# A change to a kernel

A Trainium2 kernel in raw Bass. Each change is traced through the code before it is run; then its result is given, and at the end why.

## The inputs

From the reference program:

~~~python
D_MODEL = 1024
BATCH = 1
SEQ = 512
DEPTH = 2
CTX_LEN = 256
GRID_W = 64
HEAD_DIM = 64
NA_HEADS = 6
NA_KR = 8
NA_KW = 16
NA_QB = 16
NA_SPAN = NA_QB + NA_KW
SWA_HEADS = 6
SWA_KV_HEADS = 2
SWA_WINDOW = 128
SWA_BLOCK = 128
FNET_GROUPS = 4
FNET_GROUP_DIM = 64
NA_WIDTH = NA_HEADS * HEAD_DIM
SWA_WIDTH = SWA_HEADS * HEAD_DIM
SWA_KV_WIDTH = SWA_KV_HEADS * HEAD_DIM
FNET_WIDTH = FNET_GROUPS * FNET_GROUP_DIM
D_MIX = NA_WIDTH + SWA_WIDTH + FNET_WIDTH
D_IN = 3 * NA_WIDTH + SWA_WIDTH + 2 * SWA_KV_WIDTH + FNET_WIDTH
IN_SPLITS = (NA_WIDTH, 2 * NA_WIDTH, 3 * NA_WIDTH, 3 * NA_WIDTH + SWA_WIDTH,
             3 * NA_WIDTH + SWA_WIDTH + SWA_KV_WIDTH, 3 * NA_WIDTH + SWA_WIDTH + 2 * SWA_KV_WIDTH)
D_FF = 256 * ((8 * D_MODEL // 3 + 255) // 256)
N_SUB = 3
N_MOD = 3 * N_SUB
MACARON_WEIGHT = 0.5
ROPE_BASE = 10000.0
RMS_EPS = 1e-6
NEG_INF = -1e30
CHUNK = 64
N_META = 16
EPS = 1e-6
N_EVEN = (DEPTH + 1) // 2
N_ODD = DEPTH // 2
CONV_W = 4
LRU_WIDTH = D_MODEL
def setup_inputs(seed=0):
    out = dict(first_inputs(seed))
    for name, value in second_inputs(seed + 1).items():
        if name != "x":
            out[name + "_2"] = value
    return out
def setup_inputs(seed=0):
    import zlib
    import numpy as np
    out = dict(_drawn_inputs(seed))
    spreads = {}
    factors = {'g_pre': 7.904,
     'g_post': 8.0,
     'na_rpb': 8.0,
     'swa_sink': 8.0,
     'lru_b_a_2': 25.487,
     'lru_b_x_2': 12.716,
     'ssd_d_2': 17.777,
     'odd_norm_2': 2.676,
     'ssd_conv_b_2': 3.334,
     'ssd_norm_2': 3.876}
    for name, (base, spread) in spreads.items():
        noise = np.random.default_rng([zlib.crc32(name.encode()), seed]).standard_normal(out[name].shape)
        drawn = base * np.exp(spread * noise) if base else spread * noise
        out[name] = __import__('jax').numpy.asarray(drawn.astype(out[name].dtype))
    for name, factor in factors.items():
        out[name] = (out[name] * factor).astype(out[name].dtype)
    return out
~~~

## The kernel

This version passes the check below. Parts that the changes do not touch are left out, as marked.

~~~python
from contextlib import ExitStack, contextmanager
import numpy as np
import concourse.bass as bass
from concourse import mybir
F32 = mybir.dt.float32
F32R = mybir.dt.float32r
ALU = mybir.AluOpType
ACT = mybir.ActivationFunctionType
AX_X = mybir.AxisListType.X
P = 128
D = 1024
DT = D // P
SEQ = 512
# ... lines 14 to 18 left out
DEPTH = 2
# ... lines 20 to 22 left out
S_PARTS = [(0, 2), (2, 4), (6, 4), (10, 4), (14, 4), (18, 4)]
S_UNITS = 4 + 4 * len(S_PARTS)
RUN = 4
RUNS = len(S_PARTS) - 1
PRODUCTS = 7 * RUN
N_MOD = 9
HD = 64
# ... lines 30 to 36 left out
NA_KEYS = [(0, 1), (0, 1, 2), (1, 2, 3), (2, 3)]
NA_TILES = [(0, 0), (0, 1), (1, 0), (1, 1), (1, 2), (3, 2), (3, 3)]
NA_BIAS = [0, 2, 2, 5]
SB_W = 1344
PRIME = 4
BF16 = mybir.dt.bfloat16
MOD_TILES = N_MOD * DT
MOD_FIRST = 2 * DT
MOD_DVE = 9
# ... lines 46 to 56 stand in the diff
        before = [[(m, p - 1)] if p else [] for m in (3, 4)]
        if p < RUN - 1:
            order += [(1, p)] + before[0] + [(7, p)] + before[1] + [(6, p), (2, p), (5, p)]
        else:
            order += [(1, p)] + before[0] + [(6, p)] + before[1] + [(5, p), (7, p), (3, p), (2, p), (4, p)]
    return order
ORDER = run_order()
AT = {mp: n for n, mp in enumerate(ORDER)}
PURE = {1: (0, 0), 2: (0, 1), 4: (1, 1)}
SUM_BANK = {3: 6, 6: 6, 5: 7, 7: 7}
def sum_step(m, p):
    return AT[m, p] - {5: 6, 6: 4, 7: 5 if p < RUN - 1 else 4, 3: 6}[m]
# ... lines 69 to 101 left out
def build(nc, xT, ctxT, metaT, const, masks, condb, condc, modw, wu, wg, rpb, rope, four, four_c, gatew, kept, out, stop=99):
    NU = wu.shape[0]
    BASE = 16512
    at = [BASE]
    def place(name, shape, dt, offset=None):
        size = 4 * int(np.prod(shape[1:]))
        if offset is None:
# ... lines 109 to 116 left out
    G4 = place("hidden_parts4", [P, 2, 4, T1], F32R, a_arena)
# ... lines 118 to 120 left out
    X12 = place("h_sums", [P, 2, 2, 4, T1 // 2], F32R, BASE)
    MOD0 = place("mod_first", [P, 4, D], F32, a_arena)
    MOD0B = place("mod_first_b", [P, 5, D], F32, a_arena + 49664)
    MODP = place("mod_first_k", [P, MOD_FIRST - MOD_DVE, DT, P], F32, BASE + DT * TOT * 4)
# ... lines 125 to 129 left out
    Y = place("y_tok", [P, T1 // P, D], F32)
    VB = place("normed", [P, DT, T1], F32, a_y)
# ... lines 132 to 141 left out
    TS = place("silu_gate", [P, 2, T1], F32, a_t + 6144)
    V = place("to_split", [P, 2, T1], F32, a_t)
# ... lines 144 to 150 left out
    MODW = place("mod_ring", [P, 2, D], F32, a_t + 12288)
    JUNK = place("mod_products", [P, D], BF16, a_t + 20480)
# ... lines 153 to 183 left out
    XS = place("ssd_x", [P, DT, T2], F32, a_arena + 16896)
    BC = place("ssd_bc", [P, 4, T2], F32, a_arena + 33792)
# ... lines 186 to 214 left out
    PS = nc.alloc_psum_tensor("psum", [P, 4, 1024], F32)
# ... lines 216 to 239 left out
    w_hi, w_split, unit_done = sem("w_hi"), sem("w_split"), sem("unit_done")
    silu_ready, psum_read = sem("silu_ready"), sem("psum_read")
    v_ready, v_hi, v_split = sem("v_ready"), sem("v_hi"), sem("v_split")
# ... lines 243 to 247 left out
    bank_done, bank_read = sem("y_bank_done"), sem("y_bank_read")
# ... lines 249 to 252 left out
    normed_ready, hsum_ready, hsum_hi, hsum_split = sem("normed_ready"), sem("h_sum_ready"), sem("h_sum_hi"), sem("h_sum_split")
# ... lines 254 to 298 left out
        for hi, (a, z) in enumerate(post):
# ... lines 300 to 312 left out
    for idx, sub in enumerate(subs):
# ... lines 314 to 366 left out
    def bank(b, w=SEQ, rows=P):
        return PSF[0:rows, b * SEQ:b * SEQ + w]
# ... lines 369 to 378 left out
    def normed(i, j):
        return VB[:, 4 * i:4 * i + 4, HT * j:HT * j + HT]
# ... lines 381 to 392 left out
    def sum_bank(m):
        return bank(SUM_BANK[m]).rearrange("p (k c) -> p k c", k=4)
# ... lines 395 to 402 left out
    def att_steps(sub):
        both = sub["T"] == T1
        steps = []
        for ot in range(6):
            na = ot < 3
            for t in range(6 if both else 4):
                st = dict(ot=ot, t=t, na=na, q=(ot if na else 6 + ot - 3), k=(3 + ot if na else 9),
                          vcol=[2 * ot * HD, 2 * ot * HD + HD] if na else [384, 384 + HD],
                          sink=None if na else ot - 3, first=t in (0, 4), last=t in (3, 5), end=t == (5 if both else 3),
# ... lines 412 to 416 left out
                st.update(tr=2 + (len(st["tt"]) == 5), tr0=sum(x["tr"] for x in steps))
# ... lines 418 to 423 left out
    with nc.Block() as block:
        @block.sync
        def _(sp):
            def mod_first(t):
                dst = mod0(t) if t < MOD_DVE else MODP[:, t - MOD_DVE].rearrange("p k m -> p (k m)")
                sp.dma_start(dst, modw[t]).then_inc(mod0_in[t], 16)
# ... lines 430 to 433 left out
            def pair_load(r):
                if r >= 3:
                    P_, unit = (r - 3) // 2, (r - 3) % 2
                    g, p = P_ // RUN, P_ % RUN
                    sp.wait_ge(wsum_ready, 4 * RUN * g + max(SUM_N[m, p] for m in ((7, 6, 3) if unit == 0 else (7, 5))))
                    sp.wait_ge(block_low_pure, 3 * RUN * g + max(LOW_PURE_N[m, p] for m in ((1, 2) if unit == 0 else (4,))))
# ... lines 440 to 451 left out
            def fast_loads(u, sub):
                fo, b = sub["fo"], sub["in"]
                first, out0, per_pair, per_out = MOD_PLAN[fo]
                tiles = iter(range(mod_first_of(fo), mod_first_of(fo + 1)))
                def mods(n):
                    for _, t in zip(range(n), tiles):
                        mod_load(t)
# ... lines 459 to 464 left out
                mods(first + 1)
                w_load(u + 2)
                w_load(u + 3)
                r = 2 * RUN * RUNS * fo
                end_r = r + 2 * RUN * RUNS
                w_load(u + 4)
                sp.wait_ge(unit_done, b["u"] + 3)
# ... lines 472 to 475 left out
                mods(out0)
                u += 6
                for g in range(RUNS):
                    for p in range(RUN):
# ... lines 480 to 482 left out
                                r += 1
                            if p == 0:
                                w_load(u + x)
                        mods(per_pair)
                    w_load(u + 2)
                    if g == RUNS - 1:
                        sp.wait_ge(product_done, PRODUCTS * RUNS * (fo + 1))
                        x_load(fo, 0, 2)
                    w_load(u + 3)
# ... lines 492 to 498 stand in the diff
            def x_load(fo, k0, k1):
                for k in range(k0, k1):
                    if fo:
                        sp.dma_start(XT[:, k], kept[:, k * TOT:(k + 1) * TOT]).then_inc(x_back, 16)
                    else:
                        sp.dma_start(XT[:, k, META:META + SEQ], xT[:, k]).then_inc(x_back, 16)
                        sp.dma_start(XT[:, k, META + SEQ:TOT], ctxT[:, k]).then_inc(x_back, 16)
                        sp.dma_start(XT[:, k, 0:META], metaT[:, k]).then_inc(x_back, 16)
            sp.dma_start(CBC[:].rearrange("p a n -> p (a n)"), condb).then_inc(cond_in, 16)
# ... lines 508 to 521 left out
            for idx, sub in enumerate(subs):
                if sub["fo"] is not None:
# ... lines 524 to 530 left out
        def _(pool):
            def low_part(u, s, i=0):
                pool.wait_ge(w_hi, u + 1)
                pool.tensor_tensor(SPL[:, s % 2, 1], RAW[:, s % 2], SPL[:, s % 2, 0].bitcast(F32),
                                   ALU.subtract).then_inc(w_split, 1)
# ... lines 536 to 543 left out
            for sub in subs:
                if sub["fo"] is None:
# ... lines 546 to 548 left out
                for x in range(2):
                    pool.wait_ge(w_hi, start + x + 3)
                    pool.tensor_tensor(W2[x][:, 1], RAW[:, x], W2[x][:, 0].bitcast(F32), ALU.subtract).then_inc(w_split, 1)
                low_parts(start + 4, 4)
                u = start + 8
                for g in range(RUNS):
# ... lines 555 to 558 left out
        def _(act):
            step = Chain(act, act_step)
            def high_part(u0, i, j):
                u = u0 + j
                if u >= n_units:
                    return
                act.wait_ge(raw_in[u % 2], (i * 2 + (u // 2 + 1)) * 16)
                if u >= 2:
                    act.wait_ge(unit_done, i * 4 + (u - 1))
                act.activation(SPL[:, u % 2, 0], RAW[:, u % 2], ACT.Copy).then_inc(w_hi, 1)
            def split_high(dst, src, e):
                act.wait_ge(v_ready, e + 1)
                act.activation(dst, src, ACT.Copy).then_inc(v_hi, 1)
            def squares(src, T, sq, wait=None):
                for m in range(DT):
# ... lines 574 to 576 left out
                    act.activation(SQ[:, m % 2, 0:T], src(m), ACT.Square).then_inc(sq_ready, 1)
            def root(pair, T, ready, count):
                n = T // P
                act.wait_ge(ready, count)
                ins = act.activation(ST[:, 1, 0:n], PS[:, pair % 4, 0:n], ACT.Sqrt, scale=1.0 / D, bias=col("eps"))
                if T % P:
                    ins = act.activation(ST[0:T % P, 1, n:n + 1], PS[0:T % P, pair % 4, n:n + 1], ACT.Sqrt, scale=1.0 / D,
                                         bias=col("eps", 0, 1, T % P))
                ins.then_inc(root_ready, 1)
            def entry_root(sub, hi):
                a, z = sub["halves"][hi]
# ... lines 588 to 590 left out
            def entry_squares(sub, before=None):
                for hi, (a, z) in enumerate(sub["halves"]):
                    for m in range(DT):
                        if before is not None:
                            act.wait_ge(resid_ready, before["xr"] + 8 * hi + m + 1)
                        act.activation(SQE[:, m, a:z], XT[:, m, META + a:META + z], ACT.Square).then_inc(esq_ready, 1)
                        if hi == 0 and m == DT - 1 and before is not None or hi == 1 and m == 2 and before is None:
                            entry_root(sub, 0)
            def pre_apply(sub, e0):
                l, s = sub["l"], sub["s"]
                for hi, (a, z) in enumerate(sub["halves"]):
                    for k in range(DT):
                        act.wait_ge(v_ready, e0 + 8 * hi + k + 1)
                        src = V[:, k % 2, a:z] if sub["fo"] is None else VB[:, k, a:z]
                        act.activation(H[:, 0, k, a:z], src, ACT.Identity, bias=mod_col(l, 3 * s, k, int(a >= SEQ))).then_inc(v_hi, 1)
                        if hi == 0 and k == 1:
                            entry_root(sub, 1)
            def ffn(sub, b):
                T = sub["T"]
                u, e, silu = b["u"], b["e"] + 16, b["silu"]
                for part, (f0, nf) in enumerate(F_PARTS):
                    with act.Fori(0, nf // 2) as i:
                        for j in range(4):
                            act.wait_ge(unit_done, i * 4 + (u + j + 1))
                            high_part(u, i, j + 2)
                            if j < 2:
                                act.wait_ge(v_ready, i * 2 + (e + j - 1))
                                act.activation(TS[:, j, 0:T], PS[:, (u + j) % 4, 0:T], ACT.Silu).then_inc(silu_ready, 1)
                            else:
                                split_high(G[:, 0, bass.ds(i * 2 + (j - 2), 1), 0:T].rearrange("p a t -> p (a t)"),
                                           V[:, j - 2, 0:T], i * 2 + (e + j - 2))
                    u += 2 * nf
                    e += nf
                    silu += nf
                    if part < len(F_PARTS) - 1:
                        out_units(u)
                    else:
                        last_out_units(sub, u)
                    u += 8
            def fast_ffn(sub, b):
                T, l, s, fo = sub["T"], sub["l"], sub["s"], sub["fo"]
                u, e = b["u"], b["e"] + 16
                if fo == 2:
                    act.wait_ge(product_done, PRODUCTS * RUNS * fo)
                    act.wait_ge(wsum_ready, 4 * RUN * RUNS * fo)
                    act.wait_ge(block_low_pure, 3 * RUN * RUNS * fo)
# ... lines 637 to 677 stand in the diff
                    if n < 4:
                        act.wait_ge(unit_done, u + 3 + n // 2)
                    else:
                        act.wait_ge(product_done, base + n - 3)
                    if m in PURE:
                        act.wait_ge(*raw_wait(g, p, PURE[m][0]))
                        src = raw_half(g, p, *PURE[m])
                    else:
                        act.wait_ge(wsum_ready, 4 * RUN * g + SUM_N[m, p])
                        src = sum_bank(m)
                    act.activation(w_block(n, 0), src, ACT.Copy).then_inc(block_hi, 1)
                def kept(n, dst, p, signal, free):
                    act.wait_ge(product_done, base + n + 1)
                    if free > 0:
                        act.wait_ge(signal, free)
                    act.activation(dst[:], bank(c_bank(p, "Q"), HT), ACT.Copy).then_inc(kept_ready, 1)
# ... lines 694 to 699 stand in the diff
                    if 1 <= q <= PRODUCTS:
                        m, p = ORDER[q - 1]
                        P_ = pair_of(g, p)
                        if m == 1:
                            kept(q - 1, KEPT_A, p, silu11_ready, P_)
                        if m == 6:
                            kept(q - 1, KEPT_B[p % 2], p, pair_v, 2 * P_ - 2)
                        if m == 5:
                            kept(q - 1, KEPT_D, p, pair_v, 2 * P_ - 1)
                        if m == 3:
                            act.wait_ge(product_done, base + q)
                            act.activation(TS[:, 0, HT:T1], bank(c_bank(p, "Q"), HT), ACT.Silu).then_inc(silu12_ready, 1)
                    for p in range(RUN):
                        P_ = pair_of(g, p)
                        if q == AT[2, p] + 2:
# ... lines 715 to 717 left out
                            act.activation(TS[:, 0, 0:HT], KEPT_A[:], ACT.Silu).then_inc(silu11_ready, 1)
                        if q == AT[4, p] + 3:
                            act.wait_ge(pair_v, 2 * P_ + 2)
                            act.activation(G4[:, 0, p], V[:, 0], ACT.Copy).then_inc(pair_hi, 1)
            def out_units(u):
                with act.Fori(0, 2) as i:
                    for j in range(4):
                        act.wait_ge(unit_done, i * 4 + (u + j + 1))
                        high_part(u, i, j + 2)
            def last_out_units(sub, u, J=4):
                T, b = sub["T"], sub["in"]
                ys, yb = b["ys"], sub["yb"]
                def y_square(t, a, z, part):
# ... lines 731 to 733 left out
                    act.activation(SQ[:, ys % 2, 0:z - a], Y[:, t, a:z], ACT.Square, accum_out=ST[:, part, t:t + 1]).then_inc(ysq_ready, 1)
                    ys += 1
                act.preload_act_table_set("sqrt_and_others")
                for j in range(2 * J - 1):
                    act.wait_ge(unit_done, u + j + 1)
                    high_part(u, 0, j + 2)
                    if j in ((4, 5) if J == 4 else (1,)):
                        for t in range((j - 4) * (T // 256), (j - 3) * (T // 256)) if J == 4 else range(T // P):
                            act.wait_ge(bank_read, yb + t + 1)
                            y_square(t, 0, SEQ, 0)
                for hi, (a, z) in enumerate(sub["post"]):
                    for t in range(a // P, z // P):
                        act.wait_ge(bank_read, yb + T // P + t + 1)
# ... lines 747 to 750 left out
                act.wait_ge(unit_done, u + 2 * J)
                high_part(u, 0, 2 * J + 1)
            def mix(sub, b):
# ... lines 754 to 761 left out
                for j in range(16):
                    act.wait_ge(unit_done, u + j + 1)
                    high_part(u, 0, j + 2)
                for r in range(4):
                    act.wait_ge(four_a_s, 4 * mx + r + 1)
                    act.activation(FA[:, r, 0:T], PS[:, r, 0:T], ACT.Copy).then_inc(four_ev, 1)
                for r in range(2):
                    split_high(H[:, 0, 6 + r, 0:T], V[:, r, 0:T], e + r)
# ... lines 770 to 779 left out
                for i in range(-1, N + 2):
                    if i + 1 < N:
# ... lines 782 to 786 left out
                        act.activation(SB[:, a % 3, :, 1 + w:1 + w + CTX], row2(PSF[:, 2 * SEQ:4 * SEQ])[:, :, 0:CTX], ACT.Copy,
                                       scale=QSCALE).then_inc(s_ctx, 1)
                    if 0 <= i < N:
                        st, a = steps[i], a0 + i
                        w = st["w"] + CTX
                        lo = 0 if st["sink"] is not None else 1
# ... lines 793 to 800 left out
                    if 0 <= i - 1 < N:
# ... lines 802 to 805 left out
                        for x in range(2):
                            act.wait_ge(s_tr, tr0 + st["tr0"] + x + 1)
                            act.activation(PT[:, x, 0:min(w, SEQ)], bank(4 + x, min(w, SEQ)), ACT.Copy).then_inc(s_trc, 1)
                        if st["tr"] == 3:
                            act.wait_ge(s_tr, tr0 + st["tr0"] + 3)
                            act.activation(PT[:, :, SEQ:SEQ + P], row2(bank(6, 2 * P)), ACT.Copy).then_inc(s_trc, 1)
# ... lines 812 to 816 left out
            def unit_steps(u, n):
                for j in range(n):
                    act.wait_ge(unit_done, u + j + 1)
                    high_part(u, 0, j + 2)
                    yield j
            def even_layer():
# ... lines 823 to 832 left out
                for j in unit_steps(u, 8):
                    if j >= 2:
                        act.wait_ge(conv_done, j - 1)
                    act.activation(pad_row(j), two(u + j), ACT.Copy).then_inc(pad_ready, 1)
                u += 8
                act.wait_ge(conv_done, 8)
                for g in range(4):
                    for t in range(2):
# ... lines 841 to 844 left out
                        for x, (dst, bias) in enumerate(((GR, "lru_ba"), (GI, "lru_bx"))):
                            act.activation(row2(dst[:, t]), twop(2 * (m % 2) + x), ACT.Sigmoid, bias=col(bias, m)).then_inc(gate_read, 1)
# ... lines 847 to 857 left out
                for j in unit_steps(u, 8):
                    act.wait_ge(v_ready, e + j - 1)
                    act.activation(row2(TG[:, j % 2]), two(u + j), ACT.Silu).then_inc(silu_ready, 1)
# ... lines 861 to 874 left out
                for j in unit_steps(u, 12):
                    act.wait_ge(conv_done, 8 + j - 1)
                    act.activation(pad_row(j), two(u + j), ACT.Copy).then_inc(pad_ready, 1)
# ... lines 878 to 881 left out
                for j in unit_steps(u, 8):
                    act.activation(row2(Z[:, j]), two(u + j), ACT.Silu).then_inc(silu_ready, 1)
                u += 8
                act.activation(IDS[:, 0], col("ident", 0, P), ACT.Copy)
                act.activation(IDS[:, 1], col("ssd_mask", 0, P), ACT.Copy).then_inc(ssd_const, 1)
# ... lines 887 to 893 left out
                for i, (a, z) in enumerate(SSD_TILES):
# ... lines 895 to 898 left out
                    act.activation(BTOK[0:R, i], t[:, 2:4], ACT.Copy).then_inc(cb_read, 1)
# ... lines 900 to 928 left out
            def xbc_silu(j):
                act.wait_ge(conv_done, 8 + j + 1)
                dst = XS[:, j] if j < 8 else BC[:, j - 8]
                act.activation(dst, CV[:, j % 2], ACT.Silu).then_inc(xbc_ready, 1)
            def odd_layer():
# ... lines 934 to 940 left out
                for j in unit_steps(u + 24, 8):
                    act.activation(SG[:, j], PS[:, (u + 24 + j) % 4, 0:SEQ], ACT.Silu).then_inc(silu_ready, 1)
                act.preload_act_table_set("natural_log_exp_and_others")
                act.activation(IDM[:, 0], col("ident", 0, P), ACT.Copy).then_inc(sb_const, 1)
                act.activation(IDM[:, 1], col("sb_mask", 0, P), ACT.Copy).then_inc(sb_const, 1)
# ... lines 946 to 991 left out
            act.activation(PRM[:, 13:14], col("ones"), ACT.Copy).then_inc(pad_ready, PRIME)
            for i, s in enumerate((silu_ready, v_hi, sq_ready)):
                act.activation(PRM[:, i:i + 1], col("ones"), ACT.Copy).then_inc(s, PRIME)
# ... lines 995 to 1022 left out
        def _(dve):
# ... lines 1024 to 1027 left out
            def low_split(dst, src, hi, e):
                dve.wait_ge(v_hi, e + 1)
                dve.wait_ge(v_ready, e + 1)
                dve.tensor_tensor(dst, src, hi.bitcast(F32), ALU.subtract).then_inc(v_split, 1)
# ... lines 1032 to 1044 left out
            def pre(sub, b):
                l, s, e = sub["l"], sub["s"], b["e"]
                tiles = [(hi, a, z, k) for hi, (a, z) in enumerate(sub["halves"]) for k in range(DT)]
                def low(i):
                    hi, a, z, k = tiles[i]
                    dve.wait_ge(v_hi, e + i + 1)
                    dve.wait_ge(v_ready, e + i + 1)
                    dve.scalar_tensor_tensor(H[:, 1, k, a:z], normed_tile(sub, k, a, z), mod_col(l, 3 * s, k, int(a >= SEQ)),
                                             H[:, 0, k, a:z].bitcast(F32), ALU.add, ALU.subtract).then_inc(v_split, 1)
                for i, (hi, a, z, k) in enumerate(tiles):
# ... lines 1055 to 1058 left out
                    dve.scalar_tensor_tensor(normed_tile(sub, k, a, z), XT[:, k, META + a:META + z],
                                             mod_col(l, 3 * s + 1, k, int(a >= SEQ)),
                                             PS[:, 2, SEQ * hi:SEQ * hi + z - a], ALU.mult, ALU.mult).then_inc(v_ready, 1)
# ... lines 1062 to 1078 left out
            def post(sub, b, after):
                l, s = sub["l"], sub["s"]
                if sub["fo"] is not None:
                    dve.wait_ge(x_back, 16 * DT * (3 + sub["fo"]))
                for g, (hi, a, z, ms, bk) in enumerate(sub["groups"]):
                    dve.wait_ge(yt_ready, b["yt"] + g + 1)
                    for x, m in enumerate(ms):
# ... lines 1086 to 1092 left out
                        if after is not None and hi == 0 and m in (3, 5, 7):
                            entry_pair(after, m // 2 - 1)
                        if after is not None and hi == 0 and m == 7:
                            entry_pair(after, 3)
                        if after is not None and hi == 1 and m == 5:
                            entry_recip(after, 0)
            def y_add(T, t, i, u, bd, first, J=4):
                y = Y[:, t, SEQ * i:SEQ * i + SEQ] if isinstance(i, int) else Y[:, t, bass.ds(i * SEQ, SEQ)]
                if t < T // P - 1:
                    dve.wait_ge(bank_done, i * (T // P - 1) + (bd + t + 1))
                else:
                    dve.wait_ge(unit_done, i * J + (u + J))
                if first:
                    return dve.tensor_copy(y, bank(t))
                return dve.tensor_tensor(y, y, bank(t), ALU.add)
            def out_units(u, T, first, yb, bd):
                dve.wait_ge(bank_read, yb)
                with dve.Fori(0, 2) as i:
                    for t in range(T // P):
                        y_add(T, t, i, u, bd, first).then_inc(bank_read, 1)
            def last_out_units(sub, u, first, J=4):
                T = sub["T"]
                dve.wait_ge(bank_read, sub["yb"])
                for t in range(T // P):
                    y_add(T, t, 0, u, sub["bd"], first, J).then_inc(bank_read, 1)
            def last_half(sub, u, first, J=4):
                T = sub["T"]
                for t in range(T // P):
                    y_add(T, t, 1, u, sub["bd"], first, J).then_inc(bank_read, 1)
# ... lines 1122 to 1124 left out
            def mod_half(t, c):
# ... lines 1126 to 1129 left out
                dst = JUNK[:] if c == 0 else MODW[:, d % 2]
                return dve.scalar_tensor_tensor(dst, MODW[:, d % 2], 1.0, CBC[:, c], ALU.mult, ALU.mult, accum_out=MODS[:, t, c:c + 1])
            def mod_tiles(tiles, n):
                for _, t in zip(range(n), tiles):
                    mod_half(t, 0)
                    mod_half(t, 1).then_inc(mod_used, 1)
# ... lines 1136 to 1148 left out
            def ffn(sub, b):
                T = sub["T"]
                u, e, silu = b["u"], b["e"] + 16, b["silu"]
                yb, bd = b["yb"], b["bd"]
                for part, (f0, nf) in enumerate(F_PARTS):
                    with dve.Fori(0, nf // 2) as i:
                        for j in range(2):
                            dve.wait_ge(unit_done, i * 4 + (u + j + 3))
                            dve.wait_ge(silu_ready, i * 2 + (silu + j + 1))
                            dve.wait_ge(v_hi, i * 2 + (e + j - 1))
                            dve.wait_ge(v_split, i * 2 + (e + j - 1))
                            dve.tensor_tensor(V[:, j, 0:T], TS[:, j, 0:T], PS[:, (u + j + 2) % 4, 0:T],
                                              ALU.mult).then_inc(v_ready, 1)
                            g = [G[:, x, bass.ds(i * 2 + j, 1), 0:T].rearrange("p a t -> p (a t)") for x in range(2)]
                            low_split(g[1], V[:, j, 0:T], g[0], i * 2 + (e + j))
                    u += 2 * nf
                    e += nf
                    silu += nf
                    if part < len(F_PARTS) - 1:
                        out_units(u, T, part == 0, yb, bd)
                    else:
                        last_out_units(sub, u, False)
                        u_last = u
                    yb += 2 * (T // P)
                    bd += 2 * (T // P - 1)
                    u += 8
                last_half(sub, u_last, False)
            def fast_ffn(sub, b):
                T, fo = sub["T"], sub["fo"]
                u, e, silu, yb, bd = b["u"], b["e"] + 16, b["silu"], b["yb"], b["bd"]
# ... lines 1179 to 1201 stand in the diff
                def head(g):
                    for m, p in SUM_ORDER:
                        if sum_step(m, p) < -2:
                            w_sum(g, m, p)
                dve.wait_ge(hsum_split, 4 * fo + 4)
                dve.wait_ge(v_split, e + 2)
# ... lines 1208 to 1225 stand in the diff
                last_out_units(sub, u, False, 2)
                dve.wait_ge(mod_used, mod_first_of(fo + 1))
                for done in MOD_FINISH[fo]:
                    finish_mods(*done)
                last_half(sub, u, False, 2)
            def w_sum(g, m, p):
                x = sum_bank(m)
                before = [mp for mp in SUM_ORDER[:SUM_N[m, p] - 1] if SUM_BANK[mp[0]] == SUM_BANK[m]]
                if before or g:
                    dve.wait_ge(block_low_sum, 4 * RUN * g + (LOW_SUM_N[before[-1]] if before else 0))
                if m == 7:
                    dve.wait_ge(*raw_wait(g, p, 0))
                    dve.wait_ge(*raw_wait(g, p, 1))
                    ins = dve.tensor_tensor(x, raw_half(g, p, 0, 0), raw_half(g, p, 1, 0), ALU.subtract)
# ... lines 1240 to 1242 left out
                if m == 6:
                    dve.wait_ge(*raw_wait(g, p, 0))
                    dve.wait_ge(wsum_ready, 4 * RUN * g + SUM_N[5, p])
                    ins = dve.tensor_tensor(x, sum_bank(5), raw_half(g, p, 0, 0), ALU.subtract)
                if m == 3:
                    dve.wait_ge(wsum_ready, 4 * RUN * g + SUM_N[6, p])
                    ins = dve.tensor_tensor(x, raw_half(g, p, 0, 1), x, ALU.subtract)
                ins.then_inc(wsum_ready, 1)
            def w_step(g, q):
                if q + 3 < PRODUCTS:
# ... lines 1253 to 1255 left out
                    src = raw_half(g, p, *PURE[m]) if m in PURE else sum_bank(m)
                    dve.tensor_tensor(w_block(n, 1), src, w_block(n, 0).bitcast(F32), ALU.subtract)\
# ... lines 1258 to 1261 left out
            def head_steps(g):
                for q in (-3, -2):
                    w_step(g, q)
            def fast_run(g, tiles, per_pair):
                base = PRODUCTS * g
                held = {}
                for q in range(-1, PRODUCTS + 5):
                    for p in range(RUN):
                        P_ = pair_of(g, p)
                        a, b_, d = KEPT_A[:], KEPT_B[p % 2][:], KEPT_D[:]
                        c22_step = max(AT[5, p], AT[7, p]) + 2
                        if q == c22_step:
                            dve.wait_ge(kept_ready, 3 * P_ + 3)
                            dve.wait_ge(product_done, base + AT[7, p] + 1)
                            dve.tensor_tensor(d, d, bank(c_bank(p, "R"), HT), ALU.add).then_inc(c22_ready, 1)
                        if q == AT[2, p] + 1:
                            dve.wait_ge(kept_ready, 3 * P_ + 1)
                            dve.wait_ge(product_done, base + AT[2, p] + 1)
                            dve.tensor_tensor(a, a, bank(c_bank(p, "P"), HT), ALU.add).then_inc(c11_ready, 1)
                        if q == AT[4, p] + 1:
                            dve.wait_ge(kept_ready, 3 * P_ + 2)
                            dve.wait_ge(product_done, base + AT[4, p] + 1)
                            dve.tensor_tensor(b_, b_, bank(c_bank(p, "R"), HT), ALU.add).then_inc(c21_ready, 1)
                    w_step(g, q)
                    for p in range(RUN):
                        P_ = pair_of(g, p)
                        c22_step = max(AT[5, p], AT[7, p]) + 2
                        if q == max(AT[3, p] + 2, c22_step + 1):
                            dve.wait_ge(silu12_ready, P_ + 1)
                            dve.wait_ge(c22_ready, P_ + 1)
                            if P_ > 0:
                                dve.wait_ge(pair_hi, P_)
                                dve.wait_ge(pair_split, P_)
                            dve.tensor_tensor(V[:, 0, HT:T1], TS[:, 0, HT:T1], KEPT_D[:], ALU.mult).then_inc(pair_v, 1)
                        if q == AT[4, p] + 2:
                            dve.wait_ge(silu11_ready, P_ + 1)
                            dve.wait_ge(c21_ready, P_ + 1)
                            dve.tensor_tensor(V[:, 0, 0:HT], TS[:, 0, 0:HT], KEPT_B[p % 2][:], ALU.mult).then_inc(pair_v, 1)
                        if q == AT[4, p] + 4:
                            dve.wait_ge(pair_hi, P_ + 1)
                            dve.wait_ge(pair_v, 2 * P_ + 2)
                            dve.tensor_tensor(G4[:, 1, p], V[:, 0], G4[:, 0, p].bitcast(F32), ALU.subtract).then_inc(pair_split, 1)
                        if per_pair and q == AT[1, p] + 2:
                            held[p] = next(tiles)
                            mod_half(held[p], 0)
                        if per_pair and q == AT[1, p] + 4:
                            mod_half(held[p], 1).then_inc(mod_used, 1)
            def mix(sub, b):
                T, l = sub["T"], sub["l"]
                u, e, a0, mx = b["u"], b["e"] + 16, b["att"], b["mix"]
                for j in range(10):
                    dve.wait_ge(unit_done, u + j + 1)
# ... lines 1314 to 1322 left out
                def value_features(j):
                    dve.wait_ge(unit_done, u + j + 1)
# ... lines 1325 to 1354 left out
                for r in range(2):
                    dve.wait_ge(four_b_s, 2 * mx + r + 1)
                    v_free(e + r)
                    dve.tensor_copy(V[:, r, 0:T], PS[:, r, 0:T]).then_inc(v_ready, 1)
# ... lines 1359 to 1363 left out
                for i in range(-1, N + 3):
# ... lines 1365 to 1401 left out
                    if 0 <= i - 2 < N and steps[i - 2]["last"]:
# ... lines 1403 to 1415 left out
                        if st["end"]:
                            dve.memset(PRM[:, 14:15], 0.0).then_inc(v_ready, 1)
# ... lines 1418 to 1423 left out
            def pre_plain(q, un, T, gain, e):
                rstd(q)
                dve.wait_ge(rb_ready, q + 1)
                for k in range(DT + 1):
                    if k < DT:
                        v_free(e + k)
                        dve.scalar_tensor_tensor(V2[:, k % 2], XT[:, k, 0:T2], col(gain, k), PS[:, (un + 3) % 4, 0:T2],
                                                 ALU.mult, ALU.mult).then_inc(v_ready, 1)
# ... lines 1432 to 1455 left out
            def even_layer():
# ... lines 1457 to 1484 left out
                for j in range(9):
                    if j < 8:
                        dve.wait_ge(silu_ready, SI2 + j + 1)
                        v_free(e + j)
                        dve.tensor_tensor(V2[:, j % 2], TG[:, j % 2], LX[:, j], ALU.mult).then_inc(v_ready, 1)
# ... lines 1490 to 1493 left out
                for j in range(8):
                    dve.wait_ge(unit_done, u + j + 1)
                    dve.tensor_tensor(row2(XT[:, j, 0:T2]), row2(XT[:, j, 0:T2]), two(u + j), ALU.add).then_inc(psum_read, 1)
                u += 8
                dve.wait_ge(unit_done, u + 1)
# ... lines 1499 to 1545 left out
                for c in range(11):
# ... lines 1547 to 1566 left out
                    if c < 8:
                        dve.wait_ge(s_mm_, c + 1)
                        if i == 0:
                            dve.tensor_copy(STATE[:, g], bank(7)).then_inc(state_ready, 1)
                        else:
                            step(dve.tensor_tensor(heads3(STATE[:, g]), heads3(STATE[:, g]),
                                                   TOTB[:, i, 8 * g:8 * g + 8].unsqueeze(2).broadcast_to([P, 8, HD]), ALU.mult))
                            dve.tensor_tensor(STATE[:, g], STATE[:, g], bank(7), ALU.add).then_inc(state_ready, 1)
# ... lines 1575 to 1591 left out
                for k in range(DT + 1):
                    if k < DT:
                        v_free(e + k)
                        dve.scalar_tensor_tensor(V2[:, k % 2], XS[:, k], col("ssd_norm", k), PS[:, (u + 2 + k // 4) % 4, 0:T2],
                                                 ALU.mult, ALU.mult).then_inc(v_ready, 1)
# ... lines 1597 to 1599 left out
            def residual(u, sqn, T, xr):
                for j in range(8):
                    dve.wait_ge(unit_done, u + j + 1)
# ... lines 1603 to 1613 left out
            def odd_layer():
# ... lines 1615 to 1619 left out
                dve.wait_ge(unit_done, u + 1)
                dve.tensor_copy(row2(KK[:, 0]), two(u)).then_inc(psum_read, 1)
                def value_features(j):
                    dve.wait_ge(unit_done, u + j + 1)
# ... lines 1624 to 1636 left out
                for j in range(9, 16):
                    dve.wait_ge(unit_done, u + j + 1)
                    dve.tensor_copy(row2(KK[:, j - 8]), two(u + j)).then_inc(psum_read, 1)
                for j in range(16, 24):
                    dve.wait_ge(unit_done, u + j + 1)
# ... lines 1642 to 1692 left out
            def sb_out(m, e):
                dve.wait_ge(sb_pv, m + 1)
                dve.wait_ge(silu_ready, SI2 + 24)
                v_free(e + m)
                dve.tensor_tensor(V3[:, m % 2], PS[:, 3, (m % 2) * SEQ:(m % 2) * SEQ + SEQ], SG[:, m], ALU.mult).then_inc(v_ready, 1)
# ... lines 1698 to 1704 left out
            dve.memset(PRM[:, 15:16], 0.0).then_inc(bank_read, 6)
# ... lines 1706 to 1736 left out
        def _(pe):
# ... lines 1738 to 1809 left out
            def first_pair(sub, waits):
# ... lines 1811 to 1820 left out
                halves = [(a, z) for a, z in sub["halves"] if a < T]
                for hi, (a, z) in enumerate(halves):
                    done = hi == len(halves) - 1
                    for k in range(DT):
                        pe.wait_ge(v_split, e + 8 * hi + k + 1)
                        ins = column(0, k, a, z)
                        if done and k == DT - 1:
                            ins.then_inc(unit_done, 1)
# ... lines 1829 to 1837 left out
                ins.then_inc(unit_done, 1)
            def unit(u, i, j, src, T, KT, wait, ready=None, cap=DT, t0=0, w=None):
                pair = (u + j) % 4
# ... lines 1841 to 1851 left out
                ins.then_inc(unit_done, 1)
            def out_unit(u, i, j, src, T, KT, yb, ready, cap, entry, J=4, split=v_split):
# ... lines 1854 to 1856 left out
                for t in range(n):
# ... lines 1858 to 1861 left out
                    if j % J == 0:
                        pe.wait_ge(bank_read, half * n + (yb + t + 1 - n))
# ... lines 1864 to 1902 left out
            def ffn(sub, b):
                T = sub["T"]
                u, e, silu, pr, yb = b["u"], b["e"] + 16, b["silu"], b["pr"], b["yb"]
# ... lines 1906 to 1928 left out
            def fast_ffn(sub, b):
                T, fo = sub["T"], sub["fo"]
                u, e, silu, pr, yb = b["u"], b["e"] + 16, b["silu"], b["pr"], b["yb"]
# ... lines 1932 to 1954 left out
            def fast_run(g, fo, yb):
                for n, (m, p) in enumerate(ORDER):
                    P_ = pair_of(g, p)
                    if m in PURE:
                        pe.wait_ge(block_low_pure, 3 * RUN * g + LOW_PURE_N[m, p])
                    else:
                        pe.wait_ge(block_low_sum, 4 * RUN * g + LOW_SUM_N[m, p])
                    name = {1: "Q", 6: "Q", 5: "Q", 3: "Q", 7: "R", 4: "R", 2: "P"}[m]
                    to = c_bank(p, name)
                    if m in (1, 7, 2) and p < 2:
                        pe.wait_ge(bank_read, yb - T1 // P + to + 1)
                    elif m == 1:
                        pe.wait_ge(silu12_ready, P_ - 1)
                    elif m == 7:
                        pe.wait_ge(c21_ready, P_ - 1)
                    elif m == 2:
                        pe.wait_ge(c11_ready, P_ - 1)
                    elif m == 4:
                        pe.wait_ge(c22_ready, P_ + 1)
                    else:
                        pe.wait_ge(kept_ready, 3 * P_ + {6: 1, 5: 2, 3: 3}[m])
                    if m in (4, 5, 6, 7):
                        pe.wait_ge(hsum_split, 4 * fo + {5: 1, 6: 2, 7: 3, 4: 4}[m])
                    for k in range(4):
                        for n_, (wp, xp) in enumerate(((0, 0), (0, 1), (1, 0))):
                            ins = pe.matmul(bank(to, HT), w_block(n, wp)[:, k], moving(m, xp)[:, k], start=m in (1, 7, 2) and k == 0 and n_ == 0,
                                            stop=k == 3 and n_ == 2, skip_group_check=True)
                    ins.then_inc(product_done, 1)
# ... lines 1983 to 2411 left out
def unit_stream(i):
# ... lines 2413 to 2425 left out
    for l in range(DEPTH):
        ffn(l, 0)
        w = i["w_in"][l]
        pair = np.concatenate([np.arange(h * HD, h * HD + HD) for h in (0, 3, 1, 4, 2, 5)])
# ... lines 2430 to 2455 left out
def mod_tiles(w):
    tiles = np.ascontiguousarray(w.transpose(0, 2, 1)).reshape(DEPTH * MOD_TILES, P, D)
    for t in range(MOD_DVE, MOD_FIRST):
        tiles[t] = w[0][:, t * P:(t + 1) * P].reshape(DT, P, P).transpose(1, 0, 2).reshape(P, D)
    return tiles
# ... lines 2461 to 2485 left out
~~~

## The check

Each version is built for the chip and then run in the instruction-level simulator with its race detector on. The run must end, and the outputs must be finite and agree with the reference within bounds. A version can fail by a data race, a semaphore race, a deadlock, NaN or inf, wrong values, a read of memory that it has not written, or a refusal by the build. The simulator fills memory that was never written with NaN and refuses most reads of bytes that still belong to an earlier tile.

## Change 1, to the kernel above

~~~diff
--- before.py
+++ after.py
@@ -46,11 +46,11 @@
 def out_ks(KT, j, J=4):
     n = [KT // J + (x < KT % J) for x in range(J)]
     return range(sum(n[:j]), sum(n[:j + 1]))
-MOD_PLAN = [(2, 2, 1, 6), (2, 2, 1, 4), (2, 2, 1, 4)]
+MOD_PLAN = [(2, 4, 1, (5, 5, 6, 6)), (2, 2, 1, (4, 4, 4, 4)), (2, 2, 1, (4, 4, 4, 4))]
 MOD_FINISH = [[(0, 16, 64)], [(0, 64, 72), (1, 0, 32)], [(1, 32, 72)]]
 def mod_plan_count(fo):
     first, out0, pair, out = MOD_PLAN[fo]
-    return first + out0 + RUNS * RUN * pair + (RUNS - 1) * out
+    return first + out0 + RUNS * RUN * pair + sum(out)
 def run_order():
     order = []
     for p in range(RUN):
@@ -492,7 +492,7 @@
                     if g == RUNS - 1:
                         x_load(fo, 2, DT)
                     else:
-                        mods(per_out)
+                        mods(per_out[g])
                     u += 4
                 w_load(u)
                 w_load(u + 1)
@@ -637,41 +637,59 @@
                 for j in range(2):
                     act.wait_ge(raw_in[j], 16 * ((u + 2) // 2 + 1))
                     act.activation(W2[j][:, 0], RAW[:, j], ACT.Copy).then_inc(w_hi, 1)
-                for hi, (a, z) in enumerate(sub["halves"]):
-                    for k in range(DT):
+                def shift(k):
+                    for hi, (a, z) in enumerate(sub["halves"]):
                         act.wait_ge(v_split, b["e"] + 8 * hi + k + 1)
                         act.activation(VB[:, k, a:z], VB[:, k, a:z], ACT.Identity, bias=mod_col(l, 3 * s, k, int(a >= SEQ)))\
                            .then_inc(normed_ready, 1)
                 def hsum_high(dst, src, n):
                     act.wait_ge(hsum_ready, 4 * fo + n)
                     act.activation(dst, src, ACT.Copy).then_inc(hsum_hi, 1)
+                for k in range(4):
+                    shift(k)
                 for j in range(2):
                     act.wait_ge(unit_done, u + j + 1)
                     act.wait_ge(raw_in[j], 16 * ((u + 4) // 2 + 1))
                     act.activation(SPL[:, j, 0], RAW[:, j], ACT.Copy).then_inc(w_hi, 1)
+                for k in range(4, DT):
+                    shift(k)
+                for j in range(2):
                     act.activation(TS[:, j, 0:T], PS[:, (u + j) % 4, 0:T], ACT.Silu).then_inc(silu_ready, 1)
                 if fo:
                     act.wait_ge(x_kept, 16 * fo)
                 hsum_high(X12[:, 0, 0], normed(0, 0), 1)
-                hsum_high(X12[:, 1, 0], normed(1, 1), 3)
                 for j in range(2):
                     act.wait_ge(unit_done, u + j + 3)
                     split_high(G4[:, 0, j], V[:, j, 0:T], e + j)
+                    if j == 0:
+                        hsum_high(X12[:, 1, 0], normed(1, 1), 3)
                 hsum_high(X3[:, 0], normed(0, 1), 2)
                 hsum_high(quarter(0, 1, 0), normed(1, 0), 4)
                 u += 4
-                for j in range(2):
-                    act.wait_ge(unit_done, u + j + 1)
-                    high_part(u, 0, j + 2)
+                act.wait_ge(unit_done, u + 1)
+                high_part(u, 0, 2)
+                y_copies(sub, 0, u)
+                act.wait_ge(unit_done, u + 2)
+                high_part(u, 0, 3)
                 for x in range(RUNS):
-                    fast_run(RUNS * fo + x, u)
+                    fast_run(RUNS * fo + x, u, sub if x == 0 else None)
                     u += 4
                     if x < RUNS - 1:
                         for j in range(2):
                             act.wait_ge(unit_done, u + j + 1)
                             high_part(u, 0, j + 2)
                 last_out_units(sub, u, 2)
-            def fast_run(g, u):
+            def y_copies(sub, i, u):
+                n, b = sub["T"] // P, sub["in"]
+                act.wait_ge(bank_read, b["yb"] + n * i)
+                act.wait_ge(hsum_split, 4 * (sub["fo"] + 1))
+                for t in range(n):
+                    if t < n - 1:
+                        act.wait_ge(bank_done, b["bd"] + (n - 1) * i + t + 1)
+                    else:
+                        act.wait_ge(unit_done, u + 2 * i + 2)
+                    act.activation(Y[:, t, SEQ * i:SEQ * i + SEQ], bank(t), ACT.Copy).then_inc(bank_read, 1)
+            def fast_run(g, u, sub):
                 base = PRODUCTS * g
                 def block_high(n):
                     m, p = ORDER[n]
@@ -694,6 +712,8 @@
                 for q in range(-3, PRODUCTS + 4):
                     if q + 3 < PRODUCTS:
                         block_high(q + 3)
+                    if q == -1 and sub is not None:
+                        y_copies(sub, 1, u)
                     if q in (PRODUCTS - 2, PRODUCTS):
                         act.wait_ge(product_done, base + q)
                         high_part(u, 0, 4 + (q == PRODUCTS))
@@ -1179,23 +1199,27 @@
                 first, out0, per_pair, per_out = MOD_PLAN[fo]
                 tiles = iter(range(mod_first_of(fo), mod_first_of(fo + 1)))
                 mod_tiles(tiles, first)
+                def hsum_low(dst, src, hi, n):
+                    dve.wait_ge(hsum_hi, 4 * fo + n)
+                    dve.tensor_tensor(dst, src, hi.bitcast(F32), ALU.subtract).then_inc(hsum_split, 1)
+                def hidden(j):
+                    dve.wait_ge(unit_done, u + j + 3)
+                    dve.wait_ge(silu_ready, silu + j + 1)
+                    dve.tensor_tensor(V[:, j, 0:T], TS[:, j, 0:T], PS[:, (u + j + 2) % 4, 0:T], ALU.mult).then_inc(v_ready, 1)
+                dve.wait_ge(normed_ready, 16 * fo + 8)
+                dve.tensor_tensor(normed(0, 0), normed(0, 1), normed(0, 0), ALU.subtract).then_inc(hsum_ready, 1)
                 dve.wait_ge(normed_ready, 16 * (fo + 1))
-                dve.tensor_tensor(normed(0, 0), normed(0, 1), normed(0, 0), ALU.subtract).then_inc(hsum_ready, 1)
                 dve.tensor_tensor(normed(0, 1), normed(1, 1), normed(0, 1), ALU.subtract).then_inc(hsum_ready, 1)
                 dve.wait_ge(hsum_ready, 4 * fo + 1)
                 dve.tensor_tensor(normed(1, 1), normed(1, 1), normed(0, 0), ALU.subtract).then_inc(hsum_ready, 1)
+                hidden(0)
+                hsum_low(X12[:, 0, 1], normed(0, 0), X12[:, 0, 0], 1)
+                low_split(G4[:, 1, 0], V[:, 0, 0:T], G4[:, 0, 0], e)
+                hsum_low(X12[:, 1, 1], normed(1, 1), X12[:, 1, 0], 2)
+                hidden(1)
                 dve.wait_ge(hsum_ready, 4 * fo + 3)
                 dve.tensor_tensor(normed(1, 0), normed(1, 0), normed(1, 1), ALU.subtract).then_inc(hsum_ready, 1)
-                def hsum_low(dst, src, hi, n):
-                    dve.wait_ge(hsum_hi, 4 * fo + n)
-                    dve.tensor_tensor(dst, src, hi.bitcast(F32), ALU.subtract).then_inc(hsum_split, 1)
-                hsum_low(X12[:, 0, 1], normed(0, 0), X12[:, 0, 0], 1)
-                hsum_low(X12[:, 1, 1], normed(1, 1), X12[:, 1, 0], 2)
-                for j in range(2):
-                    dve.wait_ge(unit_done, u + j + 3)
-                    dve.wait_ge(silu_ready, silu + j + 1)
-                    dve.tensor_tensor(V[:, j, 0:T], TS[:, j, 0:T], PS[:, (u + j + 2) % 4, 0:T], ALU.mult).then_inc(v_ready, 1)
-                    low_split(G4[:, 1, j], V[:, j, 0:T], G4[:, 0, j], e + j)
+                low_split(G4[:, 1, 1], V[:, 1, 0:T], G4[:, 0, 1], e + 1)
                 hsum_low(X3[:, 1], normed(0, 1), X3[:, 0], 3)
                 hsum_low(quarter(0, 1, 1), normed(1, 0), quarter(0, 1, 0), 4)
                 u += 4
@@ -1208,18 +1232,22 @@
                 for part in range(RUNS + 1):
                     g = RUNS * fo + part
                     if part < RUNS:
-                        dve.wait_ge(bank_read, yb)
-                        for i in range(2):
-                            if i == 1:
-                                head(g)
-                                head_steps(g)
-                            for t in range(T // P):
-                                y_add(T, t, i, u, bd, part == 0, 2).then_inc(bank_read, 1)
-                            if i == 0:
-                                mod_tiles(tiles, per_out - 2 if part else out0)
+                        if part == 0:
+                            mod_tiles(tiles, out0)
+                            head(g)
+                            head_steps(g)
+                        else:
+                            dve.wait_ge(bank_read, yb)
+                            for i in range(2):
+                                if i == 1:
+                                    mod_tiles(tiles, per_out[part - 1] // 2)
+                                    head(g)
+                                    head_steps(g)
+                                for t in range(T // P):
+                                    y_add(T, t, i, u, bd, False, 2).then_inc(bank_read, 1)
                         fast_run(g, tiles, per_pair)
                         if part < RUNS - 1:
-                            mod_tiles(tiles, 2)
+                            mod_tiles(tiles, (per_out[part] + 1) // 2)
                         yb += 2 * (T // P)
                         bd += 2 * (T // P - 1)
                         u += 4
~~~

### Trace

1. The hunks, in order.
- MOD_PLAN: `out` becomes a tuple and out0 for fo=0 becomes 4. The total uses `sum(out)`, and SP uses `mods(per_out[g])`.
- ACT `fast_ffn`: the shifts go k-outer and are split 4+4. SPL copies precede the second four, and both Silus follow. X12[1] high moves behind the first split_high. `y_copies(sub, 0, u)` is added.
- ACT `y_copies` is new: it reads banks 0..5, writes Y and increments bank_read. `fast_run` calls it at q == -1 in the first run.
- DVE: normed sums, hidden products, low parts and splits are reordered.
- DVE part 0 loses its y_adds. Mod tiles are redistributed.

2. Mod tile totals. For fo=0 the old total is 2+2+20+4*6 = 48 and the new one is 2+4+20+22 = 48. For fo=1,2 it is 2+2+20+16 = 40 both times. `MOD_FINISH` (0,16,64) still matches 48. DVE takes `(per_out[part]+1)//2` after run `part` and `per_out[part-1]//2` in the next part: 5 = 3+2, 6 = 3+3, 4 = 2+2. Indices run 0..3, within the tuple.

3. Can SP and DVE lock over the two-slot mod ring? SP loads first+1 = 3 tiles, then four more, so the last is tile 6, which needs tile 4 used. DVE uses tiles 2..5 at `mod_tiles(tiles, out0)`, now with no y_add in front. What precedes it needs units up to u+5 only; `u += 6` after `mods(out0)` shows those weights are requested earlier. After run 0 SP wants tiles 11..15, and tile 15 needs 14 used. DVE has 10 after the run, 13 after the three, then does y_add i=0, then tiles 13 and 14. That y_add needs the next group's first two units, loaded by `w_load(u + 2)` and `w_load(u + 3)` before `mods(per_out[g])`. The body of mod_load is left out; on the printed order there is no cycle.

4. Normed counts. `shift(k)` increments once per half, so k=0..3 gives 8. `normed(0, 0)` and `normed(0, 1)` cover k 0..3 over both token halves, so `normed_ready, 16 * fo + 8` is exactly what the first subtraction reads. The others wait for 16. Shifts of k 4..7 touch other rows of VB. The v_split wait for hi=1, k=0 is e+9; DVE's `pre` produces all 16 without needing a shift.

5. Does moving the shifts behind the SPL copies close a cycle? ACT waits unit_done u+1, u+2 and raw of u+4, u+5. Those units use H, whose low parts come from v_split, not normed_ready. SP waits only `unit_done, b["u"] + 3` among the visible lines; lines 472-475 are left out. DVE's first two mod tiles precede its normed wait, so SP is not held there. Silu now runs after both unit_done waits, so its PSUM inputs are complete.

6. The interleave, fo=0:
- DVE raises hsum_ready to 3, then hidden(0) raises v_ready to e+1.
- ACT does X12[0] (needs 1), split_high e, X12[1] (needs 3), split_high e+1 (needs v_ready e+2), X3 (needs 2), quarter (needs 4).
- DVE then waits hsum_hi 1, v_hi e+1 and hsum_hi 2, does hidden(1), raises hsum_ready to 4, then waits v_hi e+2, hsum_hi 3 and 4.

Each ACT wait is met by an earlier DVE instruction and the reverse. hsum_hi order 1..4 is X12[0], X12[1], X3, quarter on both sides, so PE's `{5: 1, 6: 2, 7: 3, 4: 4}` keeps its meaning. normed(1,0) is now written after the X12 lows, but its only reader, quarter, waits for 4. By the Trainium skill's VectorE page a semaphore makes a same-engine read-after-write safe; `dve.wait_ge(hsum_ready, 4 * fo + 3)` and the hsum_hi waits supply it.

7. Is quarter(0,1) overwritten while PE still reads H? ACT writes it after the j=1 trip's `unit_done, u + j + 3` = u+4, so all four units are done. X12 lies at BASE; its first write follows all shifts, hence all of DVE's XT reads in `pre`, and x_kept when fo > 0.

8. Y and VB share a_y: 6*1024*4 = 8*768*4 = 24576 bytes. Does the ACT copy into Y overtake DVE's reads of VB? `act.wait_ge(hsum_split, 4 * (sub["fo"] + 1))` holds until the fourth low part is complete, and ACT's own reads preceded those via hsum_hi. Closed by that line.

9. y_copies values, n=6. i=0: bank_done bd+1..bd+5, last bank at unit_done u+2. i=1: bd+6..bd+10, then u+4. These equal y_add's counts with J=2. PE's second half waits bank_read yb+t+1, raised by ACT's first six. PE products with m in (1, 7, 2) and p<2, the first into each bank, wait `yb - T1 // P + to + 1`, raised by the second six. So no bank is rewritten before its copy.

10. bank_read now has two incrementing engines. Can a wait mix them? ACT starts at `bank_read >= yb`, after every earlier DVE increment. ACT's second batch waits yb+6. DVE's next increments are in part 1, behind `dve.wait_ge(bank_read, yb)` with yb raised by 12. The batches are strictly ordered; that wait also orders ACT's Y writes before DVE's accumulate.

11. ACT blocking. High part u+2 is issued before y_copies(0), which needs unit u+1, whose SPL copy is older. Then high part u+3. In fast_run, block_high(0), (1) need unit_done u+3, block_high(2) needs u+4; PE's second half needs bank reads already done and the weights of those two high parts. DVE's head_steps need block_hi of 0 and 1, available before y_copies(1). No cycle.

12. `head(g)` and `head_steps(g)` write banks 6 and 7 earlier than before. Are the hidden units' pair-3 contents still being read or written? hidden(1) waits unit_done u+4 (old u) and both silu_ready counts, so PE and ACT are done; DVE's own reads are confirmed by v_ready in low_split. Out units use banks 0..5. For g > 0, block_low_sum guards old sums.

13. PE's first out unit overwrites banks that hidden(0) reads. Its entry waits are partly left out (1854-1861), so they cannot be checked. Both versions raise v_split e+1 after hidden(0), so the set of orders a printed wait gives has not shrunk.

14. Operands: ACT Copy from an fp32 bank to SBUF is legal, and the skill says copy sits in every table set.

15. Weighing: no fault is established. The riskiest new access is ACT writing Y over VB and sharing bank_read, closed by the hsum_split wait and the yb/yb+6/yb+12 chain. The hidden SP and PE lines leave some doubt. The forecast is that the version should pass.

Verdict before the run: it passes the check (chance of passing: 82 in 100).

### Result

The version passed the check. It also gave the right result on a Trainium2 chip.

## Why change 1 passed

A near version failed with a data race:

~~~text
RaceCondition: Single-core race (core 0)
WRITE(y_tok_65) without proper synchronization with prior op READ(normed_66) which is DVE instruction #77, but this WRITE is only synchronized with DVE instructions through #76.
Prior Instruction I-7421 : DVE TensorTensor wait:S[h_sum_hi]>=3 out=[dt.float32r@h_sum3_53_set+1536:[[3072, 128], [1, 1536]]] in=[dt.float32@normed_66_set+384:[[6144, 128], [768, 4], [1, 384]], dt.float32@h_sum3_53_set:[[3072, 128], [1, 1536]]] op=AluOpType.subtract  update:S[h_sum_split]++1
[cut]
~~~

From that version to this one:

~~~diff
--- before.py
+++ after.py
@@ -683,4 +683,5 @@
                 n, b = sub["T"] // P, sub["in"]
                 act.wait_ge(bank_read, b["yb"] + n * i)
+                act.wait_ge(hsum_split, 4 * (sub["fo"] + 1))
                 for t in range(n):
                     if t < n - 1:
~~~

The place most likely to break is the new ACT copy into `Y`. `Y` ("y_tok") and `VB` ("normed") share `a_y`, and DVE still reads `VB` late in the reordered code: `hsum_low(X3[:, 1], normed(0, 1), X3[:, 0], 3)` and `hsum_low(quarter(0, 1, 1), normed(1, 0), quarter(0, 1, 0), 4)`. Before the change DVE made the first writes of `Y` itself with `y_add`, behind those reads by its own `dve.wait_ge(hsum_split, 4 * fo + 4)`. Moving the write to ACT removes that order.

The line that restores it is `act.wait_ge(hsum_split, 4 * (sub["fo"] + 1))`: each `hsum_low` increments `hsum_split` on completion, four per `fast_ffn` sublayer, so the count is met only after the last read of `VB`.

The near version lacks exactly that line. Its message names a WRITE of y_tok against a READ of normed by a DVE subtract that waits `h_sum_hi` >= 3 and writes h_sum3, which is the X3 low part; the write was ordered only through DVE instruction #76, one short of it. The fourth low part comes later still, so it was presumably exposed too (the message names only the third). The deciding rule, that another engine's write needs a semaphore wait covering the last reader, comes from the message and agrees with the skill's account of independent engines.

The trace in hindsight. Step 8 decided it: it asks whether the copy into `Y` overtakes DVE's reads of `VB` and closes on the `hsum_split` wait, the very line the near version lacks. Its sizes recount: 6*1024*4 = 8*768*4 = 24576. Step 3 rested on the left-out `mod_load` body, step 5 on lines 472-475 and step 13 on the omitted `out_unit` waits; the pass settles these for the simulator, and the chip run gave a right result.

To carry over. When a write moves to another engine and its buffer shares an address with one the old engine still reads, check that the new writer waits on a semaphore that covers the last such read; the old engine's own wait no longer covers it.
